# A change to a kernel

A Trainium2 kernel in raw Bass. Each change is traced through the code before it is run; then its result is given, and at the end why.

## The inputs

From the reference program:

~~~python
D_MODEL = 1024
BATCH = 1
SEQ = 256
DEPTH = 2
N_MIXERS = 2
N_GLA_LAYERS = (DEPTH + 1) // 2
N_SB_LAYERS = DEPTH // 2
D_FF = 2816
EPS = 1e-6
GLA_HEADS = 4
GLA_DK = D_MODEL // 2
GLA_DV = D_MODEL
GLA_HK = GLA_DK // GLA_HEADS
GLA_HV = GLA_DV // GLA_HEADS
GLA_GATE_RANK = 16
GLA_GATE_TAU = 16.0
GLA_CHUNK = 64
GLA_IN_COLS = GLA_DK + GLA_DK + GLA_DV + GLA_DV + GLA_GATE_RANK
SB_HEADS = 16
SB_HD = D_MODEL // SB_HEADS
SB_QBLOCK = 128
SB_IN_COLS = 3 * D_MODEL
DEPTH_2 = 1
N_META = 16
NORM_EPS = 1e-6
SSM_WIDTH = D_MODEL // 2
SSM_GROUP = 16
SSM_GROUPS = SSM_WIDTH // SSM_GROUP
SSM_STATE = 64
ML_WIDTH = D_MODEL
ML_HEADS = 4
ML_HEAD_DIM = ML_WIDTH // ML_HEADS
ML_CHUNK = 64
ML_CONV = 4
ML_QKV_BLOCK = 4
PEER_HEADS = 8
PEER_NKEYS = 128
PEER_EXPERTS = PEER_NKEYS * PEER_NKEYS
PEER_TOPK = 16
PEER_QDIM = 256
PEER_HALF = PEER_QDIM // 2
PEER_TOKEN_BLOCK = 256
IN_COLS = SSM_WIDTH + 2 * ML_WIDTH + 2 * D_MODEL
_drawn_inputs = setup_inputs
def setup_inputs(seed=0):
    out = dict(first_inputs(seed))
    for name, value in second_inputs(seed + 1).items():
        if name != "x":
            out[name + "_2"] = value
    return out
def setup_inputs(seed=0):
    import zlib
    import numpy as np
    out = dict(_drawn_inputs(seed))
    spreads = {}
    factors = {'ffn2_norm': 3.636,
     'gla_o_norm': 3.187,
     'ssm_a_re_2': 64.0,
     'ssm_a_im_2': 40.656,
     'ssm_log_dt_2': 42.64,
     'ssm_b_re_2': 51.456,
     'ssm_b_im_2': 51.44,
     'ssm_c_re_2': 53.32,
     'ssm_c_im_2': 53.64,
     'ssm_w_glu_2': 10.582,
     'ssm_b_glu_2': 178.587,
     'ml_conv_b_2': 3.092,
     'ml_norm_g_2': 4.697,
     'norm2_g_2': 5.113,
     'final_norm_g_2': 21.953,
     'ml_skip_2': 3.249}
    for name, (base, spread) in spreads.items():
        noise = np.random.default_rng([zlib.crc32(name.encode()), seed]).standard_normal(out[name].shape)
        drawn = base * np.exp(spread * noise) if base else spread * noise
        out[name] = __import__('jax').numpy.asarray(drawn.astype(out[name].dtype))
    for name, factor in factors.items():
        out[name] = (out[name] * factor).astype(out[name].dtype)
    return out
~~~

## The kernel

This version passes the check below. Parts that the changes do not touch are left out, as marked.

~~~python
from contextlib import ExitStack
import numpy as np
import concourse.bass as bass
from concourse import mybir
F32 = mybir.dt.float32
BF16 = mybir.dt.bfloat16
F32R = mybir.dt.float32r
U32 = mybir.dt.uint32
ACT = mybir.ActivationFunctionType
ALU = mybir.AluOpType
AX_X = mybir.AxisListType.X
P = 128
D = 1024
DC = D // P
SEQ = 256
META = 16
TOK = SEQ + META
DFF = 2816
FT = DFF // P
GLA_H, GLA_K, GLA_V, GLA_RANK, GLA_C = 4, 128, 256, 16, 64
GLA_B = SEQ // GLA_C
SB_H, SB_D = 16, 64
S5_C = 16
# ... lines 24 to 34 left out
ML_H, ML_D = 4, 256
PE_H, PE_K, PE_N = 8, 16, 128
# ... lines 37 to 51 left out
SPLIT = 4
# ... lines 53 to 55 left out
    for name, count in (
        ("ffn0", 3 * FT), ("gla_in", 24), ("gla_out", 8), ("ffn1", 3 * FT),
        ("ffn2", 3 * FT), ("sb_in", 24), ("sb_out", 8), ("ffn3", 3 * FT),
        ("w_in", 36), ("s5_glu", 2), ("s5_out", 4), ("ml_out", 8), ("w_out", 8),
        ("peer_q", 16),
    ):
# ... lines 62 to 64 left out
AT, PACKETS = packet_plan()
# ... lines 66 to 85 left out
    def settle(self, eng):
        eng.wait_ge(self.sem, self.n)
# ... lines 88 to 90 left out
    def take(self, *dims):
        n = int(np.prod(dims))
        a = self.t[:, self.at:self.at + n]
        self.at += n
        assert self.at <= self.width, self.at
        if len(dims) == 2:
            a = a.rearrange("p (a b) -> p a b", b=dims[1])
        elif len(dims) == 3:
            a = a.rearrange("p (a b c) -> p a b c", b=dims[1], c=dims[2])
        elif len(dims) == 4:
            a = a.rearrange("p (a b c d) -> p a b c d", b=dims[1], c=dims[2], d=dims[3])
        return a
# ... lines 103 to 110 left out
def parts_of(k, n):
    return k.split[:, n % SPLIT, 0, :], k.split[:, n % SPLIT, 1, :]
def wait_packet(k, pe, n):
    pe.wait_ge(k.lo_done, n + 1)
def matmul3(pe, out, w_hi, w_lo, x_hi, x_lo, start, stop, **kw):
# ... lines 116 to 128 stand in the diff
    if i is None:
        if m >= PACKETS:
            return
        act.wait_ge(k.tile_done, n + 1)
        act.wait_ge(k.landed[m % RAW], 16 * (m // RAW + 1))
    else:
        act.wait_ge(k.tile_done, i * BODY + (n + 1))
        act.wait_ge(k.landed[m % RAW], i * (16 * BODY // RAW) + 16 * (m // RAW + 1))
    act.activation(parts_of(k, m)[0], raw_slot(k, m), ACT.Copy).then_inc(k.hi_done, 1)
def split(k, dve, c, src, t0=0, T=SEQ):
    k.dve(dve.tensor_copy(k.xs[:, 0, c, t0:t0 + T], src))
    k.dve.settle(dve)
    return dve.tensor_tensor(k.xs[:, 1, c, t0:t0 + T], src, k.xs[:, 0, c, t0:t0 + T].bitcast(F32), ALU.subtract)
def keep_warm(k, pe, count, bank=4, lo=0):
    for _ in range(count):
        pe.matmul(k.ps[:, bank, lo:512], k.zero_bf[:, 0:P], k.zero_bf[:, lo:512], start=True, stop=True)
# ... lines 145 to 150 left out
def norm_act(k, act, r, x, gain, T=SEQ, t0=0, between=lambda: None):
    made, k.x_made = k.x_made, [None] * DC
    for c in range(DC if gain is not None else 0):
# ... lines 154 to 156 left out
        act.activation(k.xs[:, 0, c, t0:t0 + T], x[:, c, :], ACT.Copy, scale=g).then_inc(k.xh_ready, 1)
    between()
    for h in range(2):
        act.activation(k.sq[:, 4 * h:4 * h + 4, 0:T], x[:, 4 * h:4 * h + 4, :], ACT.Square).then_inc(k.sq_ready, 1)
# ... lines 161 to 163 left out
    act.activation(k.rms[:, 0:T], k.ps[:, 7, 0:T], ACT.Sqrt, bias=k.eps, scale=1.0 / D).then_inc(k.rms_ready, 1)
def norm_pe(k, pe, r, T=SEQ):
# ... lines 166 to 168 left out
        last = pe.matmul(k.ps[:, 7, 0:T], k.ones, k.sq[:, c, 0:T], start=(c == 0), stop=(c == DC - 1))
    last.then_inc(k.ss_ready, 1)
def norm_low(k, dve, q, x, gain, T=SEQ, t0=0):
# ... lines 172 to 177 left out
def norm_rstd(k, dve, r, T=SEQ):
# ... lines 179 to 183 left out
        last = pe.matmul(k.ps[:, 6, t:t + 1], k.rstd[0:1, t * P:(t + 1) * P], k.ones[0:1, 0:1], start=True, stop=True)
# ... lines 185 to 195 left out
def columns_act(k, act, q):
    act.wait_ge(k.col_ss, q + 1)
    act.activation(k.rcol, k.ps[:, 5:7, 0], ACT.Sqrt, bias=k.eps, scale=1.0 / D).then_inc(k.col_rms, 1)
def columns_dve(k, dve, q, ready=None):
# ... lines 200 to 203 left out
    else:
        dve.reciprocal(k.rcol, k.rcol).then_inc(ready, 1)
        dve.wait_ge(ready, 1)
class Tiles:
    def __init__(self, k, engs):
        self.k, self.engs, self.base = k, engs, (k.dve_tiles, k.act_tiles)
        k.dve_tiles += engs.count("D")
        k.act_tiles += engs.count("A")
    def wait_free(self, pe, n):
        if n >= 4:
            self.wait_emptied(pe, n - 4)
    def wait_emptied(self, pe, n):
        if self.engs[n] == "D":
            pe.wait_ge(self.k.dve_emptied, self.base[0] + self.engs[:n + 1].count("D"))
        else:
            pe.wait_ge(self.k.act_emptied, self.base[1] + self.engs[:n + 1].count("A"))
# ... lines 220 to 262 left out
    for engine in (block.scalar, block.vector, block.tensor):
# ... lines 264 to 267 left out
def all_end(k, block):
    block.scalar(lambda e: stage_end(k, e, "act"))
    block.vector(lambda e: stage_end(k, e, "dve"))
    block.tensor(lambda e: stage_end(k, e, "pe"))
# ... lines 272 to 274 left out
        for dst, src in k.first_loads:
# ... lines 276 to 278 left out
        for dst, src in k.small_loads:
# ... lines 280 to 303 left out
def s5_functions(k, act, part):
    sm = k.small
# ... lines 306 to 313 left out
def s5_steps(k, dve):
    sm = k.small
# ... lines 316 to 321 left out
    def first():
# ... lines 323 to 333 left out
    for part in (c2, TWO_PI - 6.28125 - c2):
# ... lines 335 to 370 left out
    def folded(p, c):
        def step():
            dve.scalar_tensor_tensor(out=es[:, c, :], in0=ec[:, c, :], scalar=ROUND, in1=es[:, c, :],
                                     op0=ALU.subtract, op1=ALU.subtract).then_inc(k.s5_turns, 1)
            dve.wait_ge(k.s5_turns, p + 1)
# ... lines 376 to 388 left out
    act.activation(ec, ec, ACT.Sin, bias=k.quarter, scale=-S5_TURN).then_inc(k.s5_made, 1)
def feed_forward(k, block, q, gain, packet):
# ... lines 391 to 396 left out
    base = FT * q
    @block.scalar
    def _(act):
        def first_parts():
            if packet == 0:
                for n in range(SPLIT):
                    act.wait_ge(k.landed[n], 16)
                    act.activation(parts_of(k, n)[0], raw_slot(k, n), ACT.Copy).then_inc(k.hi_done, 1)
# ... lines 405 to 424 left out
    def _(dve):
        norm_low(k, dve, e, x, gain)
        norm_rstd(k, dve, r)
        def one(b, f, n_gate, n_up, first=False):
            dve.wait_ge(k.tile_done, n_gate)
# ... lines 430 to 432 left out
            dve.wait_ge(k.tile_done, n_up)
# ... lines 434 to 442 left out
            dve.tensor_tensor(hl, h, hh.bitcast(F32), ALU.subtract).then_inc(k.h_ready, 1)
# ... lines 444 to 449 left out
        dve.wait_ge(k.tile_done, packet + 3 * FT)
        for b in range(4):
            xb = x[:, 2 * b:2 * b + 2, :]
            dve.scalar_tensor_tensor(out=xb, in0=y[:, b, :].rearrange("p (a t) -> p a t", a=2), scalar=0.5, in1=xb,
                                     op0=ALU.mult, op1=ALU.add).then_inc(k.x_added, 1)
    @block.tensor
    def _(pe):
        def half(w, b, n, wait, first=False):
# ... lines 458 to 464 left out
            last.then_inc(k.tile_done, 1)
        def down(b, n, wait, f, stop=False):
# ... lines 467 to 473 left out
            last.then_inc(k.tile_done, 1)
# ... lines 475 to 481 left out
        half(1, 1, packet + 3, packet + 4)
        down(0, packet + 4, packet + 5, base + 1)
        with pe.Fori(0, (FT - 2) // 4) as i:
            for j in range(4):
                n = packet + 5 + 3 * j
                pe.wait_ge(k.h_ready, i * 4 + (base + 1 + j))
                half(0, j % 2, n, i * BODY + (n + 1))
                half(1, j % 2, n + 1, i * BODY + (n + 2))
                down((1 + j) % 2, n + 2, i * BODY + (n + 3), i * 4 + (base + 2 + j))
        n = packet + 3 * FT - 1
# ... lines 492 to 507 stand in the diff
        for n in range(8):
            refill(k, act, packet + n)
            for step in beside[n:n + 1]:
                step(act)
    @block.vector
    def _(dve):
        for n in range(8):
            dve.wait_ge(k.tile_done, packet + n + 1)
            xb = k.x[:, n, META:TOK]
            dve.tensor_tensor(xb, k.ps[:, n % 4, 0:SEQ], xb, ALU.add).then_inc(k.dve_emptied, 1)
    k.x_made = [(k.tile_done, packet + 8)] * 4 + [(k.dve_emptied, tiles.base[0] + n + 1) for n in range(4, DC)]
def wide_packets(k, pe, n0, banks, free):
    for j in range(4):
# ... lines 521 to 523 left out
        hi, lo = (p.rearrange("p (c m) -> p c m", c=2) for p in parts_of(k, n0 + j))
# ... lines 525 to 529 left out
        last.then_inc(k.tile_done, 1)
def gated_linear_attention(k, block, gain):
    x = k.x[:, :, META:TOK]
    sm, ps = k.small, k.ps
# ... lines 534 to 538 left out
    take = k.arena.take
    H, B, C = GLA_H, GLA_B, GLA_C
# ... lines 541 to 545 left out
    zb, az, cum = take(H, SEQ), take(H, SEQ), take(H, SEQ)
# ... lines 547 to 557 left out
    tiles = Tiles(k, ["D"] * 20)
    p0 = AT["gla_in"]
    for engine in (block.scalar, block.vector, block.tensor):
        engine(lambda e: e.wait_ge(k.small_in, 16 * len(k.small_loads)))
    @block.scalar
    def _(act):
# ... lines 564 to 568 left out
        k.act(act.activation(az, az, ACT.Exp, scale=-1.0))
        k.act.settle(act)
        act.activation(az, az, ACT.Ln, bias=k.one_col).then_inc(k.gla_act, 1)
# ... lines 572 to 574 left out
        for h in range(H):
            for i in range(B):
                act.activation(eq[:, h, C * i:C * (i + 1)], cum[:, h, C * i:C * (i + 1)], ACT.Exp,
                               bias=down_[:, h, i:i + 1], scale=1.0 / 16)
                last = act.activation(ek[:, h, off[i]:off[i + 1]], cum[:, h, 0:C * (i + 1)], ACT.Exp,
                                      bias=up[:, h, i:i + 1], scale=-1.0 / 16)
# ... lines 581 to 586 left out
        def root(i):
            q = rms[:, 2 * i:2 * i + 2, :]
            act.wait_ge(k.gla_ss, i + 1)
            k.act(act.activation(q, ps[:, 4 + i, :].rearrange("p (a t) -> p a t", a=2), ACT.Ln,
                                 bias=k.eps, scale=1.0 / GLA_V))
            k.act.settle(act)
            act.activation(q, q, ACT.Exp, scale=-0.5).then_inc(k.gla_rms, 1)
        for n in range(8):
            refill(k, act, p0 + 16 + n)
            act.wait_ge(k.dve_emptied, tiles.base[0] + 13 + n)
# ... lines 597 to 705 left out
    def _(pe):
# ... lines 707 to 726 left out
        for half in range(2):
            def free():
# ... lines 729 to 778 left out
def stick_breaking(k, block, gain):
    x = k.x[:, :, META:TOK]
    ps = k.ps
# ... lines 782 to 786 left out
    take = k.arena.take
# ... lines 788 to 790 left out
    tiles = Tiles(k, ["D"] * 20)
# ... lines 792 to 795 left out
    bank = lambda h: (0, 1, 4, 5)[h % 4]
# ... lines 797 to 823 left out
    def _(dve):
        steps = list(s5_steps(k, dve))
        tables = steps[-3 * S5_PARTS:]
        steps = steps[:-3 * S5_PARTS]
        def beside(most):
            elements = 0
            while steps and elements < most:
                cost, step = steps.pop(0)
# ... lines 832 to 882 left out
    def _(pe):
# ... lines 884 to 892 left out
        for half in range(2):
            def free():
# ... lines 895 to 955 left out
    for n, (sq, T, b) in enumerate(((k.sq, SEQ, 6), (k.sq_gf, TOK, 7))):
# ... lines 957 to 980 left out
def input_and_states(k, block, final, gain):
    ps, sm = k.ps, k.small
# ... lines 983 to 986 left out
    take = k.arena.take
# ... lines 988 to 998 left out
    tiles = k.in_tiles = Tiles(k, ["D"] * 36)
    cw = sm["conv_w"].rearrange("p (c m) -> p c m", c=DC)
    bank = [0, 1, 2, 5] + [n % 3 for n in range(32)]
# ... lines 1002 to 1035 left out
    def _(dve):
# ... lines 1037 to 1039 left out
        def empty(n):
# ... lines 1041 to 1044 left out
            if n < 12:
                dst = k.u[:, n, :] if n < 4 else k.xm[:, n - 4, 3:3 + TOK]
                dve.tensor_tensor(dst, b[:, 0:TOK], k.rstd, ALU.mult).then_inc(k.dve_emptied, 1)
            else:
                dve.tensor_tensor(k.sig[:, n - 12, :], b[:, 0:SEQ], k.rstd[:, META:TOK], ALU.mult
                                  ).then_inc(k.dve_emptied, 1)
        for n in range(4):
            empty(n)
        for c in range(S5_C):
# ... lines 1054 to 1056 left out
            dve.wait_ge(k.s5_made, c // (S5_C // S5_PARTS) + 1)
            dve.wait_ge(k.s5_bu, c + 1)
            if c:
                dve.wait_ge(k.s5_h, c)
# ... lines 1061 to 1063 left out
            dve.tensor_tensor(t2[:, 1, :], br, es[:, c, :], ALU.mult).then_inc(k.s5_bu_used, 1)
            k.dve.settle(dve)
            k.dve(dve.tensor_tensor(wr, wr, t2[:, 0, :], ALU.add))
            dve.wait_ge(k.s5_bu_used, c + 1)
# ... lines 1068 to 1085 left out
            dve.scalar_tensor_tensor(out=hh[:, b, 1, :], in0=t2[:, 1, :], scalar=-1.0, in1=wi,
                                     op0=ALU.mult, op1=ALU.subtract).then_inc(k.s5_h, 1)
            if c == 0:
                k.dve(dve.reciprocal(rms_inv, k.rms_first.rearrange("p (a b) -> p a b", a=2)))
            if 1 <= c <= DC:
                g = sm["gains"][:, final * DC + c - 1:final * DC + c]
                xc = k.x[:, c - 1, META:TOK].rearrange("p (a b) -> p a b", a=2)
                dve.scalar_tensor_tensor(out=xc, in0=xc, scalar=g, in1=rms_inv, op0=ALU.mult, op1=ALU.mult)
            if c % 4 == 3:
                j = c // 4
                dve.wait_ge(k.s5_cu, c + 1)
                dve.scalar_tensor_tensor(out=y[:, j, :], in0=k.u[:, j, META:TOK], scalar=sm["s5_d"][:, j:j + 1],
                                         in1=y_ps[j], op0=ALU.mult, op1=ALU.add).then_inc(k.s5_y, 1)
    @block.tensor
    def _(pe):
        def tile(n):
            if n >= 4:
                tiles.wait_emptied(pe, n - 4 if n < 7 else n - 3)
            wait_packet(k, pe, p0 + n)
            t0, T = (0, TOK) if n < 12 else (META, SEQ)
            mm_packet(k, pe, p0 + n, ps[:, bank[n], 0:T], t0, T, chunks=None if n else DC * e0
                      ).then_inc(k.tile_done, 1)
        def bu(c):
            j, lo = c // 4, 32 * (c % 4)
            if c:
                pe.wait_ge(k.s5_bu_used, c)
# ... lines 1112 to 1115 left out
        def cu(c):
            j, lo = c // 4, 32 * (c % 4)
            pe.wait_ge(k.s5_h, c + 1)
            if c % 4 == 0 and j:
                pe.wait_ge(k.s5_y, j)
            for i, w in enumerate((cre, cim)):
                last = pe.matmul(y_ps[j][lo:lo + 32], w[:, c, :], hh[:, c % 2, i, META:TOK],
                                 start=(i == 0), stop=(i == 1), tile_position=(0, lo))
            last.then_inc(k.s5_cu, 1)
# ... lines 1125 to 1128 left out
        tiles.wait_emptied(pe, 3)
        bu(0)
        for c in range(S5_C):
            tile(5 + 2 * c)
            if c:
                cu(c - 1)
            if 6 + 2 * c < 36:
# ... lines 1136 to 1142 stand in the diff
    def _(pool):
        def low(n):
            pool.wait_ge(k.hi_done, n + 1)
            hi, lo = parts_of(k, n)
            pool.tensor_tensor(lo, raw_slot(k, n), hi.bitcast(F32), ALU.subtract).then_inc(k.lo_done, 1)
        def tap(c, j):
            return pool.tensor_tensor(k.xc[:, c, :], k.xc[:, c, :], k.taps[:, c % 4, j - 1, :], ALU.add)
        def first_taps(c):
            pool.wait_ge(k.ml_tap, c + 2)
# ... lines 1152 to 1155 left out
        def last_taps(c):
# ... lines 1157 to 1160 left out
        def diagonals(name, dst, lo, free):
            pool.wait_ge(k.s5_h, free)
            for c in range(lo, lo + 4):
                w4 = k.small[name][:, 4 * c:4 * c + 4]
                last = pool.tensor_tensor(dst[:, c, :].rearrange("p (n j) -> p n j", j=4), bcast(w4, 32),
                                          spread(k.block4, 4), ALU.mult)
            if lo:
# ... lines 1168 to 1180 stand in the diff
    cols = ((0, SEQ), (SEQ, P + META), (SEQ + P + META, META))
    asks = (META, P, 2 * P)
    W = SEQ + P + 2 * META
    mark = k.arena.at
    take = k.arena.take
    vt = take(3, D)
    xc, bd_qk, bd_v = k.xc, k.bd_qk, k.bd_v
# ... lines 1188 to 1196 stand in the diff
    dm = over[:, 0:2 * W].rearrange("p (b t) -> p b t", b=2)
    den = over[:, 6 * SEQ:8 * SEQ].rearrange("p (b t) -> p b t", b=2)
# ... lines 1199 to 1205 stand in the diff
    rms = old[:, 6 * SEQ:8 * SEQ].rearrange("p (b t) -> p b t", b=2)
    sT = dm
    part = lambda a, i, n=P: a[0:n, cols[i][0]:cols[i][0] + cols[i][1]]
    w_if = sm["w_if"].rearrange("p (c m) -> p c m", c=24)
# ... lines 1210 to 1224 stand in the diff
        act.activation(s, s, ACT.Sigmoid).then_inc(k.sig_made, 1)
# ... lines 1226 to 1240 stand in the diff
            if h >= 2:
                act.wait_ge(k.ml_o, h - 1)
            for i, (lo, n) in enumerate(spans):
                act.activation(part(dm[:, b], i, n), ps[0:n, b, asks[i] - META:SEQ], ACT.Exp, bias=ccol[0:n, i, h:h + 1],
                               scale=-1.0)
            act.activation(em[:, b, :], ps[:, b, SEQ:2 * SEQ], ACT.Exp, scale=-1.0).then_inc(k.ml_exp, 1)
        def inverse(h):
# ... lines 1248 to 1251 left out
            act.activation(d, d, ACT.Exp, scale=-1.0).then_inc(k.ml_inv, 1)
        def root(h):
            q = rms[:, h % 2, :]
            act.wait_ge(k.ml_ss, h + 1)
            k.act(act.activation(q, ps[:, 4 + h % 2, 0:SEQ], ACT.Ln, bias=k.eps, scale=1.0 / ML_D))
            k.act.settle(act)
            act.activation(q, q, ACT.Exp, scale=-0.5).then_inc(k.ml_rms, 1)
# ... lines 1259 to 1267 stand in the diff
            if h >= 2:
                act.wait_ge(k.ml_ss, h - 1)
            act.activation(hsq[:, h % 2, :], hz[:, h % 2, :], ACT.Square).then_inc(k.ml_sq, 1)
        root(ML_H - 1)
    @block.vector
# ... lines 1273 to 1279 stand in the diff
                dve.wait_ge(k.ml_gv, c - 3)
            dve.tensor_copy(v_ring[:, c % 4, :], ps[:, (2 * DC + c) % 3, 0:TOK]).then_inc(k.ml_vcopied, 1)
        def gated(j):
            dve.wait_ge(k.s5_sig, j + 1)
            k.dve(dve.tensor_tensor(yg[:, j, :], yg[:, j, :], y[:, j, :], ALU.mult))
            k.dve.settle(dve)
            split(k, dve, j, yg[:, j, :]).then_inc(k.s5_yg, 1)
# ... lines 1287 to 1293 stand in the diff
                dve.wait_ge(k.ml_vt, 2 * s + half + 1)
                dve.tensor_copy(vt[0:n, s, half * 512:(half + 1) * 512], ps[0:n, 1 + half, :]).then_inc(k.ml_vtc, 1)
        for c in range(4):
            k_copied(c)
        dve.wait_ge(k.tile_done, AT["w_in"] + 36)
        for j in range(4):
            dve.wait_ge(k.s5_gelu, j + 1)
            split(k, dve, j, y[:, j, :]).then_inc(k.s5_ys, 1)
        for c in range(4, DC):
            k_copied(c)
        for c in range(4):
            v_copied(c)
        dve.wait_ge(k.tile_done, pg + 2)
        for j in range(4):
# ... lines 1308 to 1340 stand in the diff
            dve.wait_ge(k.ml_exp, h + 1)
            for i, (lo, n) in enumerate(spans):
                first = asks[i] - lo
                t = min(P, TOK - lo) - first
                dd = part(d, i, n)[:, 0:t]
                k.dve(dve.scalar_tensor_tensor(out=dd, in0=dd, scalar=1.0, in1=k.keep_ge[0:n, first:first + t],
                                               op0=ALU.min, op1=ALU.mult))
            dve.wait_ge(k.ml_s, h + 1)
# ... lines 1349 to 1353 left out
            dve.scalar_tensor_tensor(out=d[:, 0:two], in0=ps[:, 2 + b, 0:two], scalar=sc, in1=d[:, 0:two],
                                     op0=ALU.mult, op1=ALU.mult).then_inc(k.ml_sT, 1)
        def denominator(h):
            b = h % 2
            dve.wait_ge(k.ml_num, h + 1)
# ... lines 1359 to 1362 left out
        def divided(h):
            b = h % 2
            dve.wait_ge(k.ml_inv, h + 1)
            dve.wait_ge(k.ml_o, h + 1)
# ... lines 1367 to 1370 left out
        def normed(h):
            b = h % 2
            dve.wait_ge(k.ml_hz, h + 1)
            dve.wait_ge(k.ml_rms, h + 1)
# ... lines 1375 to 1380 left out
            for e in range(2):
                c = 2 * h + e
                k.dve(dve.scalar_tensor_tensor(out=k.sig[:, c, :], in0=xc[:, c, META:TOK],
                                               scalar=sm["ml_skip"][:, c:c + 1], in1=hz[:, b, e * SEQ:(e + 1) * SEQ],
                                               op0=ALU.mult, op1=ALU.add))
            k.dve.settle(dve)
            for e in range(2):
                k.dve(dve.tensor_copy(k.xs[:, 0, 2 * h + e, 0:SEQ], k.sig[:, 2 * h + e, :]))
            k.dve.settle(dve)
            for e in range(2):
                c = 2 * h + e
# ... lines 1392 to 1401 stand in the diff
        normed(ML_H - 1)
    @block.tensor
    def _(pe):
        pe.wait_ge(k.ml_bd, 3)
        for n in range(2 * DC):
            m, c = n % 2, n // 2
            if m == 0:
# ... lines 1409 to 1424 stand in the diff
                             stop=(m == 2 and c == DC - 1), skip_group_check=True)
        def gate_v(c):
# ... lines 1427 to 1439 stand in the diff
            gate(0, c, q_all[:, c, :])
            gate(1, c, k_all[:, c, :])
            if c >= 2:
                gate_v(c - 2)
# ... lines 1444 to 1465 stand in the diff
                    pe.wait_ge(k.ml_vtc, 2 * s + half - 1)
                for c in range(4 * half, 4 * half + 4):
# ... lines 1468 to 1483 stand in the diff
            hr = k.head_row[R, h, :]
            pe.matmul(ps[:, h % 2, 0:SEQ], hr, mx[R, META:TOK], start=True, stop=True)
            pe.matmul(ps[:, h % 2, SEQ:2 * SEQ], hr, bb[R, META:TOK], start=True, stop=True).then_inc(k.ml_mb, 1)
        def scores(h):
            q = lambda e, lo, hi: q_all[:, 2 * h + e, lo:hi]
            kk = lambda e, i: k_all[:, 2 * h + e, spans[i][0]:spans[i][0] + spans[i][1]]
            if h >= 2:
                pe.wait_ge(k.ml_sT, h - 1)
            for i, (lo, n) in enumerate(spans):
                for e in range(2):
                    last = pe.matmul(part(ps[:, 2 + h % 2], i, n), kk(e, i), q(e, asks[i], TOK), start=(e == 0), stop=(e == 1),
                                     skip_group_check=True)
            last.then_inc(k.ml_s, 1)
# ... lines 1497 to 1501 left out
        def outputs(h):
            b = h % 2
            pe.wait_ge(k.ml_sT, h + 1)
            weigh(ps[:, b, 0:SEQ], lambda i, n: k.ones[0:n, :], b).then_inc(k.ml_num, 1)
            if h >= 2:
                pe.wait_ge(k.ml_rms, h - 1)
# ... lines 1508 to 1510 left out
            last.then_inc(k.ml_o, 1)
        def squares(h):
            pe.wait_ge(k.ml_sq, h + 1)
            for e in range(2):
                last = pe.matmul(ps[:, 4 + h % 2, 0:SEQ], k.ones, hsq[:, h % 2, e * SEQ:(e + 1) * SEQ],
                                 start=(e == 0), stop=(e == 1))
# ... lines 1517 to 1569 stand in the diff
    r, e0, cq = k.norms, k.early, k.columns
    k.norms += 1
    k.early += 1
    k.columns += 1
    take = k.arena.take
    NS = PE_SLOTS
    GROUPS = 2 * PE_H
    SLOTS = GROUPS * PE_K
    p0 = AT["peer_q"]
    tiles = Tiles(k, ["A"] * 16)
# ... lines 1580 to 1588 left out
    wk, cand = take(2, PE_N), take(2 * PE_N)
# ... lines 1590 to 1594 left out
    gate, total = take(2, PE_K), take(2)
# ... lines 1596 to 1605 left out
    def _(act):
        norm_act(k, act, None, x, gain)
        columns_act(k, act, cq)
        def tile(n):
            refill(k, act, p0 + n)
            act.wait_ge(k.tile_done, p0 + n + 1)
            if n >= 4:
                act.wait_ge(k.pr_s, (n - 4) // 2 + 1)
            act.activation(qT[:, n % 4, :], ps[:, n % 4, 0:SEQ], ACT.Copy).then_inc(k.act_emptied, 1)
# ... lines 1615 to 1625 left out
        def slot(n):
# ... lines 1627 to 1636 left out
            act.activation(diag[:, n % 4, :], k.ident, ACT.Copy, scale=w[:, b, s:s + 1]).then_inc(k.px_diag, 1)
            if s == PE_EXP_AT and g + 1 < GROUPS:
                exponentials(g + 1)
        def finish(t):
# ... lines 1641 to 1646 left out
            act.activation(rms[:, t:t + 1], rms[:, t:t + 1], ACT.Sqrt, bias=k.eps, scale=1.0 / D).then_inc(k.px_rms, 1)
# ... lines 1648 to 1762 left out
    def _(dve):
# ... lines 1764 to 1806 left out
        def apart(g):
            if g >= 2:
                dve.wait_ge(k.px_diag, PE_K * (g - 1))
            dve.tensor_scalar(gate[:, g % 2, :], cv, cv[:, 0:1], None, ALU.subtract).then_inc(k.pr_g, 1)
# ... lines 1811 to 1855 left out
        for step in first_route():
# ... lines 1857 to 1860 left out
        for step in gates:
            run(step)
        for g in range(GROUPS):
            steps = list(route(g + 1)) if g + 1 < GROUPS else []
# ... lines 1865 to 1875 left out
def name_semaphores(k, sem):
    (k.lo_done, k.xl_ready, k.tile_done, k.hi_done, k.xh_ready, k.sq_ready, k.ss_ready,
# ... lines 1878 to 1880 left out
     k.rows_in, k.keys_in, k.stored) = (
        sem(n) for n in """lo_done xl_ready tile_done hi_done xh_ready sq_ready ss_ready rms_ready turned
        col_ss col_rms dve_emptied act_emptied x_in consts_made small_in gate_ready
        silu_ready up_made h_made h_high h_ready x_added mix_ready gains_made
        eps_part var_made sig_made rows_in keys_in stored""".split())
    (k.gla_dve, k.gla_act, k.gla_o, k.gla_sq, k.gla_s, k.gla_ss, k.gla_rms, k.gla_silu,
     k.gla_wlr, k.gla_pe, k.gla_lr, k.gla_qk, k.gla_st, k.gla_copied) = (
        sem(n) for n in """gla_dve gla_act gla_o gla_sq gla_s gla_ss gla_rms gla_silu gla_wlr gla_pe gla_lr
        gla_qk gla_st gla_copied""".split())
    (k.sb_z, k.sb_sp, k.sb_ln, k.sb_log, k.sb_av, k.sb_exp, k.sb_w) = (
        sem(n) for n in """sb_z sb_sp sb_ln sb_log sb_av sb_exp sb_w""".split())
    (k.s5_act, k.s5_er, k.s5_th, k.s5_h, k.s5_turns, k.s5_made, k.s5_y, k.s5_gelu, k.s5_sig,
     k.s5_bu, k.s5_bu_used, k.s5_cu, k.s5_ys, k.s5_yg) = (
        sem(n) for n in """s5_act s5_er s5_th s5_h s5_turns s5_made s5_y s5_gelu s5_sig s5_bu s5_bu_used s5_cu
# ... lines 1895 to 1903 stand in the diff
        sem(n) for n in """px_dot px_diag px_free px_ids px_rms px_out""".split())
def build_program(nc, ins, out, upto=99, probe=None):
    with ExitStack() as ctx:
        k = Shared()
# ... lines 1908 to 1911 left out
        k.split = ctx.enter_context(nc.sbuf_tensor("split", [P, SPLIT, 2, D], F32R))
        k.xs = ctx.enter_context(nc.sbuf_tensor("xs", [P, 2, DC, TOK], F32R))
        k.h = ctx.enter_context(nc.sbuf_tensor("h", [P, 2, 2, SEQ], F32R))
        k.ps = ctx.enter_context(nc.psum_tensor("ps", [P, 8, 512], F32))
# ... lines 1916 to 1922 left out
        k.dve = Counted(ctx.enter_context(nc.semaphore("dve_steps")))
# ... lines 1924 to 1927 left out
        take = k.arena.take
# ... lines 1929 to 1932 left out
        k.ones, k.neg_ones, k.ident = take(P), take(P), take(P)
# ... lines 1934 to 1939 left out
        k.ones_row = take(TOK)
# ... lines 1941 to 1955 left out
        block = ctx.enter_context(nc.Block())
# ... lines 1957 to 2008 left out
def lay_out(a):
    a = {n: np.asarray(v) for n, v in a.items()}
    def columns(w, width=P):
        kc = w.shape[0] // P
# ... lines 2013 to 2052 left out
    chunks = lambda w: w.reshape(-1, P, w.shape[-1]).transpose(1, 0, 2).reshape(P, -1)
# ... lines 2054 to 2089 left out
~~~

## The check

Each version is built for the chip and then run in the instruction-level simulator with its race detector on. The run must end, and the outputs must be finite and agree with the reference within bounds. A version can fail by a data race, a semaphore race, a deadlock, NaN or inf, wrong values, a read of memory that it has not written, or a refusal by the build. The simulator fills memory that was never written with NaN and refuses most reads of bytes that still belong to an earlier tile. The race detector takes semaphore waits and drains, with what follows from them, as order. Queue order serves between TensorE's matmuls and transposes, except in the row-tile case below; on another engine it does not order a compute instruction's write after an earlier compute instruction's read, whatever the distance. It also counts as data races, when nothing orders them, two engines on one PSUM bank and 32-partition quadrant, reads included; two matmuls from different row tiles of one tiling mode into one bank and quadrant; and two Pool instructions in which different Q7 cores both read or both write the same 16 partitions, the cores being counted from each operand's start partition. A wait on an engine's compute instruction covers its earlier compute instructions. Most reads of SBUF or PSUM bytes last written under another tensor's name are refused, padding included.

## Change 1, to the kernel above

~~~diff
--- before.py
+++ after.py
@@ -116,13 +116,17 @@
     pe.matmul(out, w_hi, x_hi, start=start, stop=False, **kw)
     pe.matmul(out, w_hi, x_lo, start=False, stop=False, **kw)
     return pe.matmul(out, w_lo, x_hi, start=False, stop=stop, **kw)
-def mm_packet(k, pe, n, out, t0=0, T=SEQ, kc=DC, col=0, chunks=None):
+def mm_packet(k, pe, n, out, t0=0, T=SEQ, kc=DC, col=0, chunks=None, arrives=None, leaves=None):
     hi, lo = (p.rearrange("p (c m) -> p c m", c=kc) for p in parts_of(k, n))
     for c in range(kc):
         if chunks is not None:
             pe.wait_ge(k.xl_ready, chunks + c + 1)
+        if arrives is not None:
+            pe.wait_ge(arrives[0], arrives[1] + c + 1)
         last = matmul3(pe, out, hi[:, c, col:col + 128], lo[:, c, col:col + 128],
                        k.xs[:, 0, c, t0:t0 + T], k.xs[:, 1, c, t0:t0 + T], c == 0, c == kc - 1)
+        if leaves is not None and c < kc - 1:
+            last.then_inc(leaves, 1)
     return last
 def refill(k, act, n, i=None):
     m = n + SPLIT
@@ -492,16 +496,17 @@
         down((FT - 1) % 2, n, n + 1, base + FT, stop=True)
         keep_warm(k, pe, WARM)
     k.x_made = [(k.x_added, 4 * q + c // 2 + 1) for c in range(DC)]
-def add_projection(k, block, packet, ready, count, beside=()):
+def add_projection(k, block, packet, ready, count, beside=(), by_chunk=False):
     tiles = Tiles(k, ["D"] * 8)
     @block.tensor
     def _(pe):
         for n in range(8):
             if n == 0:
-                pe.wait_ge(ready, count)
+                pe.wait_ge(ready, count - DC + 1 if by_chunk else count)
             tiles.wait_free(pe, n)
             wait_packet(k, pe, packet + n)
-            mm_packet(k, pe, packet + n, k.ps[:, n % 4, 0:SEQ]).then_inc(k.tile_done, 1)
+            arrives = (ready, count - DC) if n == 0 and by_chunk else None
+            mm_packet(k, pe, packet + n, k.ps[:, n % 4, 0:SEQ], arrives=arrives).then_inc(k.tile_done, 1)
         keep_warm(k, pe, 18)
     @block.scalar
     def _(act):
@@ -1136,7 +1141,7 @@
                 tile(6 + 2 * c)
             if c + 1 < S5_C:
                 bu(c + 1)
-        cu(S5_C - 1)
+        k.last_states = lambda: cu(S5_C - 1)
     k.arena.at = mark
 def convolve(k, block, first, last):
     @block.gpsimd
@@ -1168,13 +1173,17 @@
                 last.then_inc(k.ml_bd, 1)
             else:
                 k.pool(last)
-        steps = [lambda c=c, part=part: part(c) for c in range(0, DC, 2) for part in (first_taps, last_taps)]
-        for name, dst, free in (("wv", k.bd_v, 4), ("wq", k.bd_qk[:, 0], 8), ("wk", k.bd_qk[:, 1], 8)):
-            steps += [lambda a=(name, dst, lo, free): diagonals(*a) for lo in (0, 4)]
         for n in range(first, last):
             low(n)
-            for step in steps[n - first:n - first + 1]:
-                step()
+            i = n - first
+            if i < DC:
+                (last_taps if i % 2 else first_taps)(i - i % 2)
+            elif i < DC + 2:
+                diagonals("wv", k.bd_v, 4 * (i % 2), 4)
+            elif i < DC + 4:
+                diagonals("wq", k.bd_qk[:, 0], 4 * (i % 2), DC)
+            elif i < DC + 6:
+                diagonals("wk", k.bd_qk[:, 1], 4 * (i % 2), DC)
 def mlstm(k, block):
     ps, sm = k.ps, k.small
     spans = ((0, P), (P, P), (2 * P, TOK - 2 * P))
@@ -1188,9 +1197,10 @@
     ec, es = k.s5_ec, k.s5_es
     q_all, k_all, v_ring = es[:, DC:2 * DC, :], ec[:, 4:4 + DC, :], ec[:, 12:16, :]
     k.arena.at = k.states_at
-    g8, gf = take(TOK), take(TOK)
+    g8 = take(TOK)
     gi = g8
     az, cs, mx, bb = take(TOK), take(TOK), take(TOK), take(TOK)
+    gf, cp = ps[:, 0, 0:TOK], ps[:, 5, 0:TOK]
     k.arena.at = k.xc_end
     ccol = take(3, ML_H)
     over = es[:, 0:DC, :].rearrange("p c j -> p (c j)")
@@ -1199,7 +1209,8 @@
     hz = ec[:, 0:4, :].rearrange("p c j -> p (c j)")[:, 0:4 * SEQ].rearrange("p (b t) -> p b t", b=2)
     y, yg = k.sq[:, 0:4, 0:SEQ], k.sq[:, 4:8, 0:SEQ]
     tiles, pg, po = k.in_tiles, AT["s5_glu"], AT["s5_out"]
-    wide_bank = (3, 4, 6, 7)
+    glu_bank = (6, 7, 3, 4)
+    out_bank = (6, 7)
     old = k.small_all[:, SMALL["c_re"][0]:SMALL["b_im"][0] + SMALL["b_im"][1]]
     hsq = old[:, 0:4 * SEQ].rearrange("p (b t) -> p b t", b=2)
     em = old[:, 4 * SEQ:6 * SEQ].rearrange("p (b t) -> p b t", b=2)
@@ -1210,15 +1221,16 @@
     R = slice(0, ML_H)
     @block.scalar
     def _(act):
+        act.wait_ge(k.s5_h, S5_C)
         for c in range(DC):
             act.wait_ge(k.ml_qkv, 2 * c + 1)
-            act.activation(q_all[:, c, :], ps[:, (2 * c) % 3, 0:TOK], ACT.Copy).then_inc(k.act_emptied, 1)
+            act.activation(q_all[:, c, :], ps[:, (2 * c) % 5, 0:TOK], ACT.Copy).then_inc(k.act_emptied, 1)
         act.preload_act_table(ACT.Sigmoid)
         for j in range(4):
             act.wait_ge(k.tile_done, pg + j // 2 + 1)
             if j % 2 == 0:
                 refill(k, act, pg + j // 2)
-            act.activation(yg[:, j, :], ps[:, wide_bank[j], 0:SEQ], ACT.Sigmoid, bias=sm["b_glu"][:, j:j + 1]
+            act.activation(yg[:, j, :], ps[:, glu_bank[j], 0:SEQ], ACT.Sigmoid, bias=sm["b_glu"][:, j:j + 1]
                            ).then_inc(k.s5_sig, 1)
         act.wait_ge(k.dve_emptied, tiles.base[0] + 36)
         s = k.sig[:, 2 * DC:3 * DC, :]
@@ -1226,15 +1238,15 @@
         act.wait_ge(k.ml_gate, 1)
         act.activation(g8[0:2 * ML_H, :], ps[0:2 * ML_H, 5, 0:TOK], ACT.Identity, bias=k.b_if[:, :]).then_inc(k.ml_act, 1)
         act.preload_act_table_set(EXP_AND_LN)
-        refill(k, act, po)
         act.wait_ge(k.ml_gf, 1)
-        act.activation(gf[R, :], ps[R, 0, 0:TOK], ACT.Copy).then_inc(k.ml_act, 1)
-        act.wait_ge(k.ml_dve, 1)
+        k.act(act.activation(az[R, :], gf[R, :], ACT.Abs))
+        k.act.settle(act)
         k.act(act.activation(az[R, :], az[R, :], ACT.Exp, scale=-1.0))
         k.act.settle(act)
         act.activation(az[R, :], az[R, :], ACT.Ln, bias=k.one_col[R, :]).then_inc(k.ml_act, 1)
-        for n in range(1, 4):
-            refill(k, act, po + n)
+        act.wait_ge(k.ml_dve, 1)
+        act.activation(cs[R, :], cp[R, :], ACT.Copy).then_inc(k.ml_act, 1)
+        refill(k, act, po)
         def decays(h):
             b = h % 2
             act.wait_ge(k.ml_mb, h + 1)
@@ -1259,9 +1271,13 @@
         decays(0)
         decays(1)
         for h in range(ML_H):
+            if h < 2:
+                refill(k, act, po + h + 1)
             inverse(h)
             if h >= 1:
                 root(h - 1)
+            if h == 1:
+                refill(k, act, po + 3)
             if h + 2 < ML_H:
                 decays(h + 2)
             act.wait_ge(k.ml_hz, h + 1)
@@ -1273,7 +1289,7 @@
     def _(dve):
         def k_copied(c):
             dve.wait_ge(k.ml_qkv, 2 * c + 2)
-            dve.tensor_copy(k_all[:, c, :], ps[:, (2 * c + 1) % 3, 0:TOK]).then_inc(k.ml_kc, 1)
+            dve.tensor_copy(k_all[:, c, :], ps[:, (2 * c + 1) % 5, 0:TOK]).then_inc(k.ml_kc, 1)
         def v_copied(c):
             dve.wait_ge(k.ml_qkv, 2 * DC + c + 1)
             if c >= 4:
@@ -1287,7 +1303,7 @@
         def s5_out(n):
             dve.wait_ge(k.tile_done, po + n // 2 + 1)
             s = k.sig[:, 8 + n, :]
-            dve.tensor_tensor(s, s, ps[:, wide_bank[n % 4], 0:SEQ], ALU.mult).then_inc(k.dve_emptied, 1)
+            dve.tensor_tensor(s, s, ps[:, out_bank[n % 2], 0:SEQ], ALU.mult).then_inc(k.dve_emptied, 1)
         def vt_copied(s):
             n = spans[s][1]
             for half in range(2):
@@ -1308,33 +1324,28 @@
             gated(j)
         for c in range(4, DC):
             v_copied(c)
+        dve.wait_ge(k.ml_act, 2)
+        k.dve(dve.scalar_tensor_tensor(out=gf[R, :], in0=gf[R, :], scalar=0.0, in1=az[R, :],
+                                       op0=ALU.min, op1=ALU.subtract))
+        k.dve.settle(dve)
+        k.dve(dve.tensor_tensor_scan(gf[R, :], k.ones_row[R, 0:TOK], gf[R, :], 0.0, ALU.mult, ALU.add))
+        k.dve.settle(dve)
+        dve.tensor_tensor(cp[R, :], gi[R, :], gf[R, :], ALU.subtract).then_inc(k.ml_dve, 1)
+        dve.wait_ge(k.ml_dve, 1)
+        k.dve(dve.tensor_tensor_scan(mx[R, :], k.ones_row[R, 0:TOK], cp[R, :], 0.0, ALU.mult, ALU.max))
+        k.dve.settle(dve)
+        dve.tensor_tensor(bb[R, :], gf[R, :], mx[R, :], ALU.add).then_inc(k.ml_dve, 1)
         dve.wait_ge(k.sig_made, 2)
         s5_out(0)
         s5_out(1)
-        dve.wait_ge(k.ml_act, 2)
-        dve.scalar_tensor_tensor(out=az[R, :], in0=gf[R, :], scalar=-1.0, in1=gf[R, :], op0=ALU.mult, op1=ALU.max
-                                 ).then_inc(k.ml_dve, 1)
-        dve.wait_ge(k.ml_act, 3)
-        k.dve(dve.scalar_tensor_tensor(out=gf[R, :], in0=gf[R, :], scalar=0.0, in1=az[R, :],
-                                       op0=ALU.min, op1=ALU.subtract))
-        k.dve.settle(dve)
-        k.dve(dve.tensor_tensor_scan(bb[R, :], k.ones_row[R, 0:TOK], gf[R, :], 0.0, ALU.mult, ALU.add))
-        k.dve.settle(dve)
-        k.dve(dve.tensor_tensor(cs[R, :], gi[R, :], bb[R, :], ALU.subtract))
-        k.dve.settle(dve)
-        k.dve(dve.tensor_tensor_scan(mx[R, :], k.ones_row[R, 0:TOK], cs[R, :], 0.0, ALU.mult, ALU.max))
-        k.dve.settle(dve)
-        dve.tensor_tensor(bb[R, :], bb[R, :], mx[R, :], ALU.add).then_inc(k.ml_dve, 1)
-        for n in range(2, 6):
-            s5_out(n)
         for s in range(3):
             vt_copied(s)
-        s5_out(6)
-        s5_out(7)
         dve.wait_ge(k.ml_cc, 1)
         for s, (lo, n) in enumerate(spans):
             last = dve.tensor_copy(ccol[0:n, s, :], ps[0:n, 0, 16 * s:16 * s + ML_H])
         last.then_inc(k.ml_dve, 1)
+        s5_out(2)
+        s5_out(3)
         def weighted(h):
             b = h % 2
             d = dm[:, b]
@@ -1392,10 +1403,15 @@
                 dve.tensor_tensor(k.xs[:, 1, c, 0:SEQ], k.sig[:, c, :], k.xs[:, 0, c, 0:SEQ].bitcast(F32), ALU.subtract
                                   ).then_inc(k.mix_ready, 1)
         weighted(0)
+        s5_out(4)
+        s5_out(5)
         for h in range(ML_H):
             denominator(h)
             if h + 1 < ML_H:
                 weighted(h + 1)
+            if h == 0:
+                s5_out(6)
+                s5_out(7)
             divided(h)
             if h:
                 normed(h - 1)
@@ -1409,16 +1425,23 @@
                 pe.wait_ge(k.ml_xc, c + 1)
             if n < 3:
                 tiles.wait_emptied(pe, (34, 35, 33)[n])
+            elif n < 5:
+                pe.wait_ge(k.s5_bu_used, S5_C)
             elif n % 2:
-                pe.wait_ge(k.act_emptied, k.act_tiles + (n - 3) // 2 + 1)
+                pe.wait_ge(k.act_emptied, k.act_tiles + (n - 5) // 2 + 1)
             else:
-                pe.wait_ge(k.ml_kc, (n - 3) // 2 + 1)
-            pe.matmul(ps[:, n % 3, 0:TOK], bd_qk[:, m, c, :], xc[:, c, :], start=True, stop=True).then_inc(k.ml_qkv, 1)
+                pe.wait_ge(k.ml_kc, (n - 5) // 2 + 1)
+            pe.matmul(ps[:, n % 5, 0:TOK], bd_qk[:, m, c, :], xc[:, c, :], start=True, stop=True).then_inc(k.ml_qkv, 1)
+            if n == 4:
+                k.last_states()
         pe.wait_ge(k.s5_ys, 4)
         for n in range(2):
             wait_packet(k, pe, pg + n)
+            if n:
+                pe.wait_ge(k.act_emptied, k.act_tiles + DC)
+                pe.wait_ge(k.ml_kc, DC)
             for i in range(2):
-                last = mm_packet(k, pe, pg + n, ps[:, wide_bank[2 * n + i], 0:SEQ], kc=4, col=P * i)
+                last = mm_packet(k, pe, pg + n, ps[:, glu_bank[2 * n + i], 0:SEQ], kc=4, col=P * i)
             last.then_inc(k.tile_done, 1)
         def gate(m, c, src):
             return pe.matmul(ps[0:2 * ML_H, 5, 0:TOK], w_if[:, DC * m + c, :], src, start=(m == 0 and c == 0),
@@ -1427,13 +1450,8 @@
             pe.wait_ge(k.ml_vcopied, c + 1)
             gate(2, c, v_ring[:, c % 4, :]).then_inc(k.ml_gv, 1)
         pe.wait_ge(k.s5_gelu, 4)
-        pe.wait_ge(k.act_emptied, k.act_tiles + DC)
-        pe.wait_ge(k.ml_kc, DC)
         for c in range(DC):
-            if c < 3:
-                if c == 0:
-                    pe.wait_ge(k.ml_kc, DC)
-            else:
+            if c >= 3:
                 pe.wait_ge(k.ml_vcopied, c - 2)
             pe.matmul(ps[:, (2 * DC + c) % 3, 0:TOK], bd_v[:, c, :], k.xm[:, c, 3:3 + TOK], start=True, stop=True
                       ).then_inc(k.ml_qkv, 1)
@@ -1444,22 +1462,20 @@
         gate_v(DC - 2)
         pe.wait_ge(k.ml_vcopied, DC)
         gate(2, DC - 1, v_ring[:, (DC - 1) % 4, :]).then_inc(k.ml_gate, 1)
+        pe.wait_ge(k.ml_act, 1)
+        pe.matmul(gf[R, :], k.ident[0:2 * ML_H, ML_H:2 * ML_H], g8[0:2 * ML_H, :], start=True, stop=True
+                  ).then_inc(k.ml_gf, 1)
         def s5_out(n):
             if n == 0:
                 pe.wait_ge(k.s5_yg, 4)
                 pe.wait_ge(k.s5_sig, 4)
             wait_packet(k, pe, po + n)
             for i in range(2):
-                if n >= 2:
-                    pe.wait_ge(k.dve_emptied, k.dve_tiles + 2 * n + i - 3)
-                last = mm_packet(k, pe, po + n, ps[:, wide_bank[(2 * n + i) % 4], 0:SEQ], kc=4, col=P * i)
+                if n:
+                    pe.wait_ge(k.dve_emptied, k.dve_tiles + 2 * n + i - 1)
+                last = mm_packet(k, pe, po + n, ps[:, out_bank[i], 0:SEQ], kc=4, col=P * i)
             last.then_inc(k.tile_done, 1)
         s5_out(0)
-        pe.wait_ge(k.ml_act, 1)
-        pe.matmul(ps[R, 0, 0:TOK], k.ident[0:2 * ML_H, ML_H:2 * ML_H], g8[0:2 * ML_H, :], start=True, stop=True
-                  ).then_inc(k.ml_gf, 1)
-        s5_out(1)
-        s5_out(2)
         for s, (lo, n) in enumerate(spans):
             for half in range(2):
                 if s:
@@ -1468,16 +1484,13 @@
                     last = pe.matmul(ps[0:n, 1 + half, (c % 4) * P:(c % 4 + 1) * P], k.xm[:, c, 3 + lo:3 + lo + n],
                                      bd_v[:, c, :], start=True, stop=True)
                 last.then_inc(k.ml_vt, 1)
-        s5_out(3)
         pe.wait_ge(k.ml_dve, 2)
-        pe.wait_ge(k.ml_act, 2)
+        pe.wait_ge(k.ml_act, 3)
         for s, (lo, n) in enumerate(spans):
             last = pe.matmul(ps[0:n, 0, 16 * s:16 * s + ML_H], cs[R, lo:lo + n], k.ident[R, R], start=True, stop=True)
         last.then_inc(k.ml_cc, 1)
         pe.wait_ge(k.ml_dve, 3)
-        pe.wait_ge(k.ml_act, 3)
         pe.wait_ge(k.ml_vtc, 6)
-        pe.wait_ge(k.dve_emptied, k.dve_tiles + 8)
         def stab(h):
             if h >= 2:
                 pe.wait_ge(k.ml_den, h - 1)
@@ -1517,53 +1530,75 @@
             last.then_inc(k.ml_ss, 1)
         stab(0)
         stab(1)
+        s5_out(1)
         scores(0)
         scores(1)
+        s5_out(2)
         for h in range(ML_H):
             outputs(h)
+            if h == 0:
+                s5_out(3)
             if h >= 1:
                 squares(h - 1)
             if h + 2 < ML_H:
                 scores(h + 2)
                 stab(h + 2)
         squares(ML_H - 1)
-        keep_warm(k, pe, 12, 7)
+        pe.wait_ge(k.dve_emptied, k.dve_tiles + 8)
+        keep_warm(k, pe, 6, 7)
     k.act_tiles += DC
     k.dve_tiles += DC
     k.mixes += 2 * ML_H
-    all_end(k, block)
     k.arena.at = mark
 def mix_out(k, block, ins):
-    tiles = Tiles(k, ["D"] * 8)
     packet = AT["ml_out"]
     ps = k.ps
+    sums = k.mixes
+    k.mixes += DC
+    late = 5
     @block.tensor
     def _(pe):
         for n in range(8):
-            tiles.wait_free(pe, n)
             wait_packet(k, pe, packet + n)
-            mm_packet(k, pe, packet + n, ps[:, n % 4, 0:SEQ]).then_inc(k.tile_done, 1)
-        keep_warm(k, pe, 44)
+            mm_packet(k, pe, packet + n, ps[:, n, 0:SEQ], arrives=None if n else (k.mix_ready, sums - DC),
+                      leaves=k.xs_free if n == 7 else None).then_inc(k.tile_done, 1)
     @block.scalar
     def _(act):
         act.dma_start(k.peer_gain, bcast_rows(ins["rows"], 0)).then_inc(k.rows_in, 16)
         act.dma_start(k.peer_keys, ins["keys"]).then_inc(k.keys_in, 16)
-        for n in range(8):
+        def high(c):
+            if c < DC - 1:
+                act.wait_ge(k.xs_free, c + 1)
+            act.wait_ge(k.mix_sum, c + 1)
+            act.activation(k.xs[:, 0, c, 0:SEQ], ps[:, c, 0:SEQ], ACT.Copy).then_inc(k.mix_high, 1)
+        for n in range(6):
             refill(k, act, packet + n)
+        for c in range(7):
+            high(c)
+        refill(k, act, packet + 6)
+        high(7)
+        refill(k, act, packet + 7)
     @block.vector
     def _(dve):
+        def total(n):
+            dve.wait_ge(k.tile_done, packet + n + 1)
+            b = ps[:, n, 0:SEQ]
+            k.dve(dve.tensor_tensor(b, b, k.sig[:, 16 + n, :], ALU.mult))
+            k.dve.settle(dve)
+            dve.tensor_tensor(b, b, k.sig[:, 8 + n, :], ALU.add).then_inc(k.mix_sum, 1)
+        def rest(c):
+            dve.wait_ge(k.mix_high, c + 1)
+            dve.tensor_tensor(k.xs[:, 1, c, 0:SEQ], ps[:, c, 0:SEQ], k.xs[:, 0, c, 0:SEQ].bitcast(F32), ALU.subtract
+                              ).then_inc(k.mix_ready, 1)
         dve.wait_ge(k.sig_made, 3)
-        for n in range(8):
-            dve.wait_ge(k.tile_done, packet + n + 1)
-            g, s = k.sig[:, 16 + n, :], k.sig[:, 8 + n, :]
-            dve.tensor_tensor(g, g, ps[:, n % 4, 0:SEQ], ALU.mult).then_inc(k.dve_emptied, 1)
-        dve.wait_ge(k.dve_emptied, tiles.base[0] + 8)
-        k.dve(dve.tensor_tensor(k.sig[:, 8:16, :], k.sig[:, 8:16, :], k.sig[:, 16:24, :], ALU.add))
-        k.dve.settle(dve)
-        for c in range(DC):
-            split(k, dve, c, k.sig[:, 8 + c, :]).then_inc(k.mix_ready, 1)
-    k.mixes += DC
-    add_projection(k, block, AT["w_out"], k.mix_ready, k.mixes)
+        for n in range(7):
+            total(n)
+        for c in range(late):
+            rest(c)
+        total(7)
+        for c in range(late, DC):
+            rest(c)
+    add_projection(k, block, AT["w_out"], k.mix_ready, k.mixes, by_chunk=True)
 def peer(k, block, gain, ins, out):
     ps = k.ps
     x = k.x[:, :, META:TOK]
@@ -1895,9 +1930,9 @@
         s5_ys s5_yg""".split())
     (k.ml_conv, k.ml_bd, k.ml_xc, k.ml_qkv, k.ml_gate, k.ml_act, k.ml_gf, k.ml_dve, k.ml_mb,
      k.ml_den, k.ml_exp, k.ml_hz, k.ml_ss, k.ml_s, k.ml_sq, k.ml_rms, k.ml_vcopied, k.ml_vt,
-     k.ml_vtc, k.ml_cc, k.ml_num, k.ml_sT, k.ml_inv, k.ml_tap, k.ml_kc, k.ml_gv, k.ml_o) = (
+     k.ml_vtc, k.ml_cc, k.ml_num, k.ml_sT, k.ml_inv, k.ml_tap, k.ml_kc, k.ml_gv, k.ml_o, k.mix_sum, k.mix_high, k.xs_free) = (
         sem(n) for n in """ml_conv ml_bd ml_xc ml_qkv ml_gate ml_act ml_gf ml_dve ml_mb ml_den ml_exp ml_hz
-        ml_ss ml_s ml_sq ml_rms ml_vcopied ml_vt ml_vtc ml_cc ml_num ml_sT ml_inv ml_tap ml_kc ml_gv ml_o""".split())
+        ml_ss ml_s ml_sq ml_rms ml_vcopied ml_vt ml_vtc ml_cc ml_num ml_sT ml_inv ml_tap ml_kc ml_gv ml_o mix_sum mix_high xs_free""".split())
     (k.pr_s, k.pr_sc, k.pr_rcol, k.pr_t, k.pr_ht, k.pr_g, k.pr_e, k.pr_gate, k.pr_sqdone, k.px_bank) = (
         sem(n) for n in """pr_s pr_sc pr_rcol pr_t pr_ht pr_g pr_e pr_gate pr_sqdone px_bank""".split())
     (k.px_dot, k.px_diag, k.px_free, k.px_ids, k.px_rms, k.px_out) = (
~~~

### Trace

1. Hunks in order.
- `mm_packet` gains `arrives` (a wait per chunk) and `leaves` (an increment per chunk but the last).
- `add_projection` gains `by_chunk`.
- `input_and_states` puts its last `cu(15)` into `k.last_states`.
- `convolve` replaces its step list with index arithmetic.
- `mlstm`: `gf` becomes PSUM bank 0 and the new `cp` PSUM bank 5; q/k tiles rotate over 5 banks; `glu_bank` is (6,7,3,4) and `out_bank` (6,7). The scalar, vector and tensor code around ml_act, ml_dve and ml_gf is rewritten, the `s5_out` calls are spread out, and `all_end` is gone.
- `mix_out`: one bank per tile, with sums kept in PSUM; new semaphores mix_sum, mix_high, xs_free.
- `name_semaphores` names the three.

2. `convolve`. The old list ran c = 0,2,4,6 with first then last taps, then wv, wq, wk at lo 0 and 4. The new code gives i=0 first_taps(0), i=1 last_taps(0), i=7 last_taps(6), i=8 wv lo 0, i=9 wv lo 4, i=13 wk lo 4. DC is 8, so the free arguments agree. The sequence is identical.

3. q/k banks. n=0,1,2 write banks 0,1,2 after tiles 34, 35, 33 are emptied; `bank[34]`=0, `bank[35]`=1, `bank[33]`=2 (n%3 over 30, 31, 29). n=3,4 write banks 3,4 after `pe.wait_ge(k.s5_bu_used, S5_C)`. n=5 is odd and reuses bank 0, which held n=0, a q tile: act_emptied base+1. n=6 reuses bank 1 (n=1, a k tile): ml_kc 1. n=15 reuses bank 0 from n=10, q tile 5: act_emptied base+6. The counts match.

4. Could `cu(15)` after n=4 deadlock? It needs s5_h 16, from the vector engine's loop, which needs nothing from cu(15) before c=15's s5_y. The vector engine's `k_copied(0..3)` needs ml_qkv 8, thus n=7, which needs act_emptied 2 from the scalar engine. The scalar engine's GELU and ml_xc code is left out, so its order against ml_xc 3 cannot be read; no verdict is drawn from it. The new `act.wait_ge(k.s5_h, S5_C)` protects es[8:16] before q_all overwrites it.

5. GLU. n=0 writes banks 6,7 after s5_ys 4, past GELU. n=1 writes banks 3,4 after act_emptied base+8 and ml_kc 8, so the q/k readers are finished. The v tiles use banks 0,1,2, also after those waits. `s5_out(0)` reuses 6,7 after s5_sig 4. For n=1, i=0 it waits for dve_emptied base+1 (bank 6 read), for i=1 base+2; for n=3, i=1 base+6, which is the sixth read (`s5_out(5)`, bank 7). The counts agree.

6. The gate chain, engine by engine. `gf, cp = ps[:, 0, 0:TOK], ps[:, 5, 0:TOK]`, R = partitions 0..3.
- Tensor: gates accumulate in bank 5, ml_gate 1. After ml_act 1 it writes gf in bank 0, ml_gf 1. v tile c=5 used bank 0 and was awaited through ml_vcopied 8.
- Scalar: reads bank 5 into g8, ml_act 1. After ml_gf 1 it takes Abs of gf, then Exp and Ln, ml_act 2. Then `act.wait_ge(k.ml_dve, 1)` and `act.activation(cs[R, :], cp[R, :], ACT.Copy)`, ml_act 3.
- Vector: after ml_act 2 it works on gf in place with settles, then writes cp with `.then_inc(k.ml_dve, 1)`. Next comes `dve.wait_ge(k.ml_dve, 1)` and `tensor_tensor_scan(mx[R, :], k.ones_row[R, 0:TOK], cp[R, :], ...)`.

7. Operand legality there: each vector instruction has one PSUM tensor input (gf or cp; gi, az and ones_row are SBUF), and the outputs are fp32, so nothing is refused by the PSUM rules in the Trainium skill's PSUM page.

8. What orders the scalar engine's read of cp against the vector engine's scan of cp? Both are released by the same ml_dve value 1. The scalar Copy signals ml_act 3, but only the tensor engine waits for it: `pe.wait_ge(k.ml_act, 3)`. The vector engine's next cross-engine wait is `dve.wait_ge(k.sig_made, 2)`, after the scan, and it carries nothing about this copy. In the other direction, the scalar engine waits for no signal after the scan: ml_dve 2 comes from the bb add and the Copy needs only 1. So two engines read bank 5, partitions 0..3, with no order either way. The bytes are only read, which in SBUF would be harmless. In PSUM, the Trainium skill's PSUM page says that two engines on one bank and quadrant collide, reads against reads included, and the check counts it. The before version kept cs, bb and the difference in SBUF, so this pair is new.

9. vt and cc. vt writes banks 1,2 after the v copies. cc writes bank 0 after ml_dve 2, when bb's read of gf is done. ml_dve 3 precedes `stab`. These are ordered.

10. xs during the late `s5_out`. `s5_out(3)` reads xs chunks 0..3 after `outputs(0)`. `normed(0)` writes xs chunk 0 after ml_rms 1, which needs ml_ss 1 from `squares(0)`, issued later on the tensor engine; matmuls complete in order. That is closed.

11. `mix_out` without the stage end. Before tile 0, the tensor engine has passed ml_sq 4 and dve_emptied base+8; banks 0..4, 6 and 7 have no reader left. Bank 5 is read by `root(3)`, but tile 5 follows tile 0's wait for all eight mix_ready, which come after ml_rms 4. sig 8+n was written by the vector engine; tile_done reaches it through the tensor engine's wait for dve_emptied base+8.

12. `mix_out` reuse. `high(0)` waits xs_free 1 (tile 7, chunk 0 done); `high(6)` waits xs_free 7; `high(7)` rests on mix_sum 8, past tile 7's completion. `rest(c)` follows mix_high c+1. `total(7)` comes after `rest(4)`, which needs mix_high 5 and mix_sum 5: no cycle. w_out tile 0 writes bank 0 after mix_ready sums+1, when `rest(0)` and `high(0)` have finished with it; tiles 1..3 follow all eight. Packet +8 comes from refill(+4), before the highs. Closed.

13. Weighing. The one established fault is step 8: the scalar Copy and the vector scan share PSUM bank 5, quadrant 0, behind the same wait, on every schedule unordered. The arithmetic stays right on paper, and no printed line shows a deadlock; the unseen order in step 4 leaves a small alternative. The forecast is a data race reported on the cp reads.

Verdict before the run: it fails with a data race (chance of passing: 9 in 100).

### Result

The version failed with a data race.

~~~text
PsumBankConflict: PSUM bank conflict (core 0): Activation READ(ps) and the earlier DVE READ(ps) both use PSUM bank 5, partitions 0-31, and nothing orders them: the earlier instruction is DVE instruction #1103 and engine Activation is only synchronized with DVE instructions through #1102.
Prior Instruction I-8692 : DVE TensorScalarPtr wait:S[ml_dve]>=1 out=[dt.float32@arena_set+20196:[[32700, 4], [1, 272]]] in=[dt.float32@arena_set+6964:[[32700, 4], [1, 272]], 0, dt.float32@ps_set+2560:[[4096, 4], [1, 272]]] op0=AluOpType.mult reverse0=False op1=AluOpType.max reverse1=False apply_transpose=False is_tensor_scalar_addr=False is_scalar_tensor_tensor=True is_tensor_tensor_scan=True negate_second_output=False  update:S[dve_steps]++1
Current Instruction I-8528 : ACT Activation wait:S[ml_dve]>=1 out=[dt.float32@arena_set+19924:[[32700, 4], [1, 272]]] in=[dt.float32@ps_set+2560:[[4096, 4], [1, 272]], 0, 1, 0] func=ActivationFunctionType.Copy  update:S[ml_act]++1
~~~

## Trying a fix

Step 8 found it: the Activation is the Copy into `cs`, and DVE #1103 is the scan into `mx`. Both wait for `ml_dve` 1, so Activation knows DVE only through #1102, the subtraction. The bank 5 reads need an edge; the scan can await `ml_act` 3.

~~~diff
--- before.py
+++ after.py
@@ -1333,4 +1333,5 @@
         dve.tensor_tensor(cp[R, :], gi[R, :], gf[R, :], ALU.subtract).then_inc(k.ml_dve, 1)
         dve.wait_ge(k.ml_dve, 1)
+        dve.wait_ge(k.ml_act, 3)
         k.dve(dve.tensor_tensor_scan(mx[R, :], k.ones_row[R, 0:TOK], cp[R, :], 0.0, ALU.mult, ALU.max))
         k.dve.settle(dve)
~~~

`ml_act` 3 is the completion of the scalar Copy, so the scan's read of bank 5 now follows it. The Copy needs only `ml_dve` 1, which the earlier subtraction gives, so no cycle arises, and no count changes. The remaining risk is a second fault hidden behind the first, such as a crossing that the removed `all_end` used to order, in lines left out. The printed handovers hold, so passing is likelier than not. Chance of passing: 80 in 100.

The patched version passed the check.

The run confirms the added wait in the simulator; the patched version was not run on a chip. The patch cures the fault: the scan now starts after the Copy has ended. It gives up only the overlap of those two reads, which bank 5 does not allow. The kept `dve.wait_ge(k.ml_dve, 1)` adds no order, since the Copy that raises `ml_act` to 3 had itself waited for that count. No printed line shows another place to mend.

## Why change 1 failed

The deciding rule stands in the Trainium skill's PSUM page, and the check shares it: two engines must not access one bank and quadrant at once, even if both only read. Before the change the difference lay in SBUF as `cs`, where the Vector engine both wrote and scanned it, and the Scalar engine had no part in it.

A chip would be exposed too: the page reports error 1004 and mostly wrong data for colliding reads, and both reads start from the same increment. Whether they overlap on a chip was not run.

The trace in hindsight. The forecast before the first run was right, and step 8 decided it. The recounts of the five-bank rotation (n=15 needs `act_emptied` base+6), of `s5_out` (base+6 for n=3, i=1) and of `xs_free` hold against the code. Step 4 met left-out Scalar code and drew no verdict from it. The patched version keeps the late `cu(15)`, the spread `s5_out` calls and the PSUM sums of `mix_out`, so its pass settles those doubts for the simulator.

To carry over. When a change moves an intermediate from SBUF into PSUM, list every read and write of its bank and quadrant and look for an order, by one wait or a chain of waits, between any two on different engines; a shared wait on the producer orders neither reader against the other.
